# A change to a kernel

A Trainium2 kernel in raw Bass. Each change is traced through the code before it is run; then its result is given, and at the end why.

## The inputs

From the reference program:

~~~python
D_MODEL = 2048
BATCH = 1
SEQ = 256
DEPTH = 1
MIX_WIDTH = D_MODEL
ATTN_HEAD_DIM = 64
ATTN_WIDTH = MIX_WIDTH // 2
ATTN_HEADS = ATTN_WIDTH // ATTN_HEAD_DIM
DILATION_PATTERNS = ((128, 1), (512, 4), (2048, 16))
QBLK = 128
GLA_WIDTH = MIX_WIDTH - ATTN_WIDTH
GLA_HEADS = 4
GLA_KEY_WIDTH = GLA_WIDTH // 2
GLA_HEAD_DK = GLA_KEY_WIDTH // GLA_HEADS
GLA_HEAD_DV = GLA_WIDTH // GLA_HEADS
GLA_GATE_RANK = 16
GLA_GATE_TAU = 16.0
GLA_CHUNK = 64
FFN_HIDDEN = -(-(8 * D_MODEL) // (3 * 256)) * 256
REL_BUCKETS = 32
REL_MAX_DISTANCE = 1024
NORM_EPS = 1e-6
IN_SIZES = (ATTN_WIDTH, ATTN_WIDTH, ATTN_WIDTH,
            GLA_KEY_WIDTH, GLA_KEY_WIDTH, GLA_WIDTH, GLA_WIDTH, 2 * GLA_GATE_RANK)
IN_WIDTH = 3 * ATTN_WIDTH + 2 * GLA_KEY_WIDTH + 2 * GLA_WIDTH + 2 * GLA_GATE_RANK
RET_HEADS = 4
RET_QK_DIM = 64
RET_V_DIM = 128
RET_WIDTH = RET_HEADS * RET_V_DIM
RET_CHUNK = 128
RET_COLS = 2 * RET_HEADS * RET_QK_DIM + 2 * RET_WIDTH
RWKV_HEADS = 8
RWKV_A_RANK = 96
def setup_inputs(seed=0):
    out = dict(first_inputs(seed))
    for name, value in second_inputs(seed + 1).items():
        if name != "x":
            out[name + "_2"] = value
    return out
def setup_inputs(seed=0):
    import zlib
    import numpy as np
    out = dict(_drawn_inputs(seed))
    spreads = {}
    factors = {'attn_norm_w': 2.85,
     'gla_gate_b_fwd': 4.306,
     'gla_gate_b_bwd': 4.354,
     'gla_norm_w': 6.629,
     'ffn_norm_w': 3.98,
     'rwkv_w_up_2': 64.0,
     'rwkv_a0_2': 8.0,
     'rwkv_k_k_2': 200.0,
     'rwkv_k_a_2': 8.0,
     'rwkv_ln_w_2': 64.0,
     'rwkv_ln_b_2': 200.0,
     'ffn_conv_b_2': 31.779,
     'norm_mix_2': 4.142,
     'norm_ffn_2': 12.69}
    for name, (base, spread) in spreads.items():
        noise = np.random.default_rng([zlib.crc32(name.encode()), seed]).standard_normal(out[name].shape)
        drawn = base * np.exp(spread * noise) if base else spread * noise
        out[name] = __import__('jax').numpy.asarray(drawn.astype(out[name].dtype))
    for name, factor in factors.items():
        out[name] = (out[name] * factor).astype(out[name].dtype)
    return out
~~~

## The kernel

This version passes the check below. Parts that the changes do not touch are left out, as marked.

~~~python
from contextlib import ExitStack
import math
import numpy as np
import concourse.bass as bass
from concourse import mybir
ALU = mybir.AluOpType
ACT = mybir.ActivationFunctionType
AX = mybir.AxisListType.X
F32 = mybir.dt.float32
R32 = mybir.dt.float32r
ds = bass.ds
P = 128
S = 256
ST = S // P
D = 2048
# ... lines 16 to 23 left out
GRANK = 16
# ... lines 25 to 35 left out
CH = 64
NCH = S // CH
LOADS = 4
UK, UN = 4, 512
# ... lines 40 to 97 left out
class Kit:
    def __init__(self, nc, ctx, ins, at):
        self.nc, self.ins, self.at = nc, ins, at
# ... lines 101 to 120 left out
        self.stat = sb("stat", [P, 64])
        self.modT = sb("modT", [P, 2 * KT])
        self.modcols = sb("modcols", [P, 6 * D // P])
        self.ps = ctx.enter_context(nc.psum_tensor("ps", [P, 8, 512], F32))
        self.weights_in = [self.sem(f"weights_in{i}") for i in range(LOADS)]
        self.w_hi, self.w_lo, self.a_hi, self.a_lo = (
            self.sem(n) for n in ("weights_hi", "weights_lo", "act_hi", "act_lo"))
        self.ada_w = [self.sem("ada_w0"), self.sem("ada_w1")]
        self.ada_acc, self.ada_sum, self.ada_out = (self.sem("ada_" + n) for n in ("acc", "sum", "out"))
        self.weights_used = self.sem("weights_used")
        self.pair_free = [self.sem(f"pair_free{i}") for i in range(2)]
        self.dve_order = self.sem("dve_order")
        self.act_order = self.sem("act_order")
        self.loaded = self.sem("loaded")
        self.x_added, self.added = self.sem("x_added"), 0
        self.down_sums, self.down_out = self.sem("down_sums"), 0
# ... lines 137 to 175 left out
    def cols(self, name, k):
        return self.col[:, COLS[name] + k:COLS[name] + k + 1]
    def dve(self, ins):
        self.dve_steps += 1
        ins.then_inc(self.dve_order, 1)
        self.nc.vector.wait_ge(self.dve_order, self.dve_steps)
# ... lines 182 to 185 left out
def flat(ap):
    return ap.rearrange("p a b -> p (a b)")
def load(kit, sp, l, i, src, split=None):
    if l >= LOADS:
        sp.wait_ge(kit.w_lo, (2 * (l - LOADS) + 2 if split is None else split) + 16 * i)
# ... lines 191 to 201 left out
def split_hi(kit, act, n, i, m=None):
    m = n if m is None else m
    act.wait_ge(kit.weights_in[(m // 2) % LOADS], 16 * (m // (2 * LOADS) + 1) + 32 * i)
    if n >= SPLITS:
        act.wait_ge(kit.weights_used, n - SPLITS + 1 + 16 * i)
    raw = raw_half(kit, m)
    kit.nc.scalar.activation(kit.slots(n, i)[0], raw, ACT.Copy).then_inc(kit.w_hi, 1)
def split_lo(kit, dve, n, i, m=None):
    dve.wait_ge(kit.w_hi, n + 1 + 16 * i)
    raw = raw_half(kit, n if m is None else m)
    hi, lo = kit.slots(n, i)
    kit.nc.vector.tensor_tensor(lo, raw, hi.bitcast(F32), ALU.subtract).then_inc(kit.w_lo, 1)
def multiply_block(kit, pe, x, form, j, n0, i, use, mid=None):
# ... lines 215 to 218 left out
    for u in range(8):
        n = n0 + u
        w_hi, w_lo = kit.slots(n, i)
        pe.wait_ge(kit.w_lo, n + 1 + 16 * i)
        for kk in range(2):
            k = 2 * u + kk
            a = kk * UN
            for m in range(3):
                for q in ((0, 1) if form == "rows" else (0, 2, 1, 3)):
# ... lines 228 to 240 left out
                    ins = nc.tensor.matmul(out, lhsT=lhsT, rhs=rhs, start=start and m == 0,
                                           stop=(k == KT - 1 and m == 2), skip_group_check=True)
        ins.then_inc(kit.weights_used, 1)
        if mid and u == 0:
            mid()
def run_turns(eng, start, turns, body):
# ... lines 247 to 249 left out
    elif turns - start == 1:
        body(start)
def bring_root(kit, col=33):
    kit.nc.scalar.activation(kit.stat[:, col:col + 1], kit.c("ones")[:, 0:1], ACT.Sqrt)
def rms_root(kit, act, r):
    act.wait_ge(kit.n_mean, r + 1)
    kit.nc.scalar.activation(kit.stat[:, 19:20], kit.stat[:, 19:20], ACT.Sqrt).then_inc(kit.n_rms, 1)
class Final:
    def __init__(self, kit, weight, down, wide, out):
# ... lines 259 to 264 stand in the diff
                                       ).then_inc(self.s_final, 1)
    def weighted(self, dve, t, n):
# ... lines 267 to 272 stand in the diff
        kit.nc.vector.reciprocal(stat[:, 20 + t:21 + t], stat[:, 18 + t:19 + t]).then_inc(kit.s_recip, 1)
        dve.wait_ge(kit.s_recip, 3 + t)
    def added(self, dve, n):
        kit, nc, stat = self.kit, self.kit.nc, self.kit.stat
        if n == 0:
            dve.wait_ge(kit.loaded, self.down.loaded)
            self.weighted(dve, 0, n)
        elif n == 2:
            dve.wait_ge(self.down.s_square, 3)
            kit.dve(nc.vector.tensor_reduce(stat[:, 16:17], stat[:, 0:3], AX, ALU.add))
            nc.vector.tensor_scalar(stat[:, 18:19], stat[:, 16:17], 1.0 / D, NORM_EPS, ALU.mult, ALU.add
# ... lines 284 to 303 stand in the diff
        kit.nc.scalar.activation(at, at, ACT.Sqrt).then_inc(kit.n_rms, 1)
    def scale(self, act, t):
        wide = self.wide[t][:, :]
        act.wait_ge(self.kit.s_recip, 3 + t)
        act.wait_ge(self.s_wide, 1 + t)
        self.kit.nc.scalar.activation(wide, wide, ACT.Copy, scale=self.kit.stat[:, 20 + t:21 + t]).then_inc(self.s_finals, 1)
# ... lines 310 to 315 stand in the diff
        x = self.kit.x
        sp.wait_ge(self.s_finals, 1)
# ... lines 318 to 330 stand in the diff
def spread(kit, out, col):
    return kit.nc.tensor.transpose(out, col.broadcast_to([P, P]), kit.c("ident"))
def turn_sums(kit, acc, bank):
    for q in range(8):
        step = kit.nc.tensor.transpose(kit.ps[:, bank + q // 4, (q % 4) * P:(q % 4 + 1) * P], acc[:, q * P:(q + 1) * P],
                                       kit.c("ident"))
    return step
def reduce_sums(kit, a, bank):
    return kit.nc.vector.tensor_reduce(kit.modcols[:, ds(a, 8)], kit.ps[:, bank:bank + 2, :].rearrange(
        "p b (q n) -> p (b q) n", n=P), AX, ALU.add)
def add_bias(kit, a, count):
    b = COLS["b_ada_2"] + a
    cols = kit.modcols[:, a:a + count]
    kit.dve(kit.nc.vector.tensor_tensor(cols, cols, kit.col[:, b:b + count], ALU.add))
class Ada:
    def __init__(self, kit, w, acc, free=None):
        self.kit, self.w, self.acc, self.free = kit, w, acc, free
    def load(self, sp, lead, j, m):
        kit = self.kit
# ... lines 350 to 359 left out
        nc, kit = self.kit.nc, self.kit
# ... lines 361 to 373 left out
    def sums(self, pe, lead, j, bank=6):
        nc, kit = self.kit.nc, self.kit
# ... lines 376 to 382 left out
    def turned(self, pe, lead, j, bank=6):
        kit = self.kit
# ... lines 385 to 388 left out
    def reduced(self, dve, lead, j, bank=6):
        kit = self.kit
        dve.wait_ge(kit.ada_sum, lead + j)
        reduce_sums(kit, 8 * (lead - 1) + 8 * j, bank).then_inc(kit.ada_out, 1)
    def copy(self, dve, lead, j, bank=6):
        kit = self.kit
# ... lines 395 to 407 left out
def multiply_part(kit, pe, part, n, u, x_hi, x_lo, begun=None):
    nc, j = kit.nc, part.j
    w_hi, w_lo = kit.slots(n)
    per = UNIT // part.width
    for step in range(3 * per):
# ... lines 413 to 424 left out
        for q in ((0, 1) if part.form == "rows" else (0, 2, 1, 3)):
# ... lines 426 to 437 left out
            ins = nc.tensor.matmul(out, lhsT=lhsT, rhs=rhs, start=start and m == 0, stop=ends and m == 2,
                                   skip_group_check=True)
    ins.then_inc(kit.weights_used, 1)
def small_vectors(kit):
    ins = kit.ins
# ... lines 443 to 473 left out
class FirstMixer:
# ... lines 475 to 483 left out
        self.kit, self.mem, ins = kit, mem, kit.ins
# ... lines 485 to 509 left out
        for half in range(2):
# ... lines 511 to 525 left out
        kit.units = n
        kit.pairs = counts
# ... lines 528 to 571 left out
        self.R = t("token_scale", 112, [P, S])
        self.sc = t("attn_sc", 105, [P, 3, 4, ST])
        self.last = t("gla_last", 105.25, [P, 2, GH * NCH])
# ... lines 575 to 604 left out
    def sync(self, sp):
        kit, ins, nc = self.kit, self.kit.ins, self.kit.nc
# ... lines 607 to 611 left out
        for c in range(4):
            if c < 2:
                raw = kit.raw[:, c, :].rearrange("p (k n) -> p k n", k=UK)
                for h in range(2):
                    cols = slice(c * UN + h * UN // 2, c * UN + (h + 1) * UN // 2)
# ... lines 617 to 620 left out
            else:
                cols = slice(c * UN, (c + 1) * UN)
# ... lines 623 to 635 left out
        for l in range(4, len(srcs)):
# ... lines 637 to 657 left out
            if l == 52:
                sp.wait_ge(self.s_O, GH)
                for c in range(4):
                    cols = slice(c * UN, (c + 1) * UN)
# ... lines 662 to 668 left out
        kit = self.kit
# ... lines 670 to 672 left out
        elif k in (2, 6, 8, 12):
# ... lines 674 to 683 left out
        kit, nc = self.kit, self.kit.nc
# ... lines 685 to 716 left out
    def turn_pack(self, pe, n):
        kit = self.kit
        if n:
            pe.wait_ge(self.s_col, n)
        _, w, _ = self.packs[n]
# ... lines 722 to 728 left out
        kit, nc, ps = self.kit, self.kit.nc, self.kit.ps
# ... lines 730 to 800 left out
    def logits(self, pe, h):
        kit, nc, ps = self.kit, self.kit.nc, self.kit.ps
# ... lines 803 to 808 left out
        q, k, _ = self.qkv[h // 8]
# ... lines 810 to 817 left out
        kit, nc, ps = self.kit, self.kit.nc, self.kit.ps
# ... lines 819 to 827 left out
        kit, nc, ps = self.kit, self.kit.nc, self.kit.ps
# ... lines 829 to 844 left out
        bank, half = {(0, 0): (5, 0), (1, 1): (5, 1), (1, 0): (6, 0), (0, 1): (6, 1), (0, 2): (4, 0), (1, 2): (7, 0)}[d, n]
# ... lines 846 to 849 left out
        return self.kit.nc.tensor.matmul(self.update(d, n), lhsT=self.krow[pb:pb + CH, d, t, h * GK:(h + 1) * GK],
                                         rhs=self.gv[pb:pb + CH, t, h * GV:(h + 1) * GV], start=True, stop=True)
    def gla_products(self, pe, h):
        kit, nc, ps = self.kit, self.kit.nc, self.kit.ps
# ... lines 854 to 884 left out
        kit, nc, ps = self.kit, self.kit.nc, self.kit.ps
# ... lines 886 to 891 left out
        for both in zip(lower, upper):
# ... lines 893 to 899 left out
        kit = self.kit
# ... lines 901 to 904 left out
        kit, nc = self.kit, self.kit.nc
# ... lines 906 to 920 left out
        kit, nc, ps = self.kit, self.kit.nc, self.kit.ps
        stat = kit.stat
# ... lines 923 to 1033 left out
        kit, nc = self.kit, self.kit.nc
        half = int(p.name[-1]) * UN
# ... lines 1036 to 1050 left out
        kit = self.kit
# ... lines 1052 to 1056 left out
        kit, nc = self.kit, self.kit.nc
# ... lines 1058 to 1072 left out
    def pack_out(self, dve, n):
        _, w, at = self.packs[n]
        dve.wait_ge(self.s_packT, n + 1)
        self.kit.nc.vector.tensor_copy(self.kit.col[:, at:at + w], self.kit.ps[:, 6, 0:w]).then_inc(self.s_col, 1)
    def scaled_out(self, dve, p):
        kit, nc = self.kit, self.kit.nc
# ... lines 1079 to 1085 left out
        R = self.R[:, :].unsqueeze(1).broadcast_to([P, 4, S])
# ... lines 1087 to 1096 left out
        kit, nc = self.kit, self.kit.nc
# ... lines 1098 to 1103 left out
    def vector_side(self, dve, n):
        kit, nc, ps, stat = self.kit, self.kit.nc, self.kit.ps, self.kit.stat
# ... lines 1106 to 1121 left out
        if n == self.STACK + 1:
            lo = slice(2 * 2 * GRANK, P)
# ... lines 1124 to 1176 left out
        for half in range(2):
# ... lines 1178 to 1197 left out
        kit, nc = self.kit, self.kit.nc
# ... lines 1199 to 1201 left out
        kit, nc, ps = self.kit, self.kit.nc, self.kit.ps
# ... lines 1203 to 1214 left out
    def gates(self, dve, n):
        kit, nc = self.kit, self.kit.nc
        A, B, G, last = self.A, self.B, self.G, self.last
# ... lines 1218 to 1257 left out
        kit, nc, ps = self.kit, self.kit.nc, self.kit.ps
# ... lines 1259 to 1274 left out
        kit, nc = self.kit, self.kit.nc
# ... lines 1276 to 1282 left out
        kit, nc = self.kit, self.kit.nc
# ... lines 1284 to 1301 left out
    def glu_hi(self, act, n):
        kit, nc, stat = self.kit, self.kit.nc, self.kit.stat
# ... lines 1304 to 1311 left out
        if off < 2 and 0 <= c < 4:
            for k in range(4 * c + 2 * off, 4 * c + 2 * off + 2):
                act.wait_ge(self.s_g2T, k + 1)
                nc.scalar.activation(self.x_hi2[:, k, :], kit.ps[:, 4 + k % 4, 0:S], ACT.Identity,
                                     scale=kit.cols("ffn_norm_w", k)).then_inc(self.s_g2hi, 1)
# ... lines 1317 to 1319 left out
        if n == self.R2 + 4:
            act.wait_ge(self.s_R, 2)
            nc.scalar.activation(self.R[:, :], kit.ps[:, 7, 0:S], ACT.Copy).then_inc(self.s_Rout, 1)
    def glu_lo(self, dve, n):
        kit, nc, stat = self.kit, self.kit.nc, self.kit.stat
# ... lines 1325 to 1342 left out
class Glu:
    def __init__(self, kit, mixer, ada, act_out, tmp, w_gate, w_up, head_next):
        self.kit, self.mixer, self.ada, self.tmp, self.head_next = kit, mixer, ada, tmp, head_next
        self.w_gate, self.w_up, self.outf = w_gate, w_up, flat(act_out)
        self.first, self.uses, self.lead = kit.units, list(kit.pairs), kit.ada_groups
# ... lines 1348 to 1351 left out
        kit.units = self.first + 16 * self.turns
        kit.pairs = [u + self.turns for u in self.uses]
        self.down = None
# ... lines 1355 to 1363 left out
        kit, first = self.kit, self.first
# ... lines 1365 to 1375 left out
    def tensor(self, pe):
        kit, mixer, first, uses = self.kit, self.mixer, self.first, self.uses
        x = mixer.x_hi2, mixer.x_lo2
        def body(i, j, _, summed):
            mid = (lambda: self.ada.turned(pe, self.lead, j)) if summed else None
            if isinstance(i, int) and i == 0:
                for pair in range(2):
                    part = Part("T", None, 0, pair, 8, ())
                    pe.wait_ge(kit.pair_free[pair], uses[pair] + 1)
                    for u in range(8):
# ... lines 1386 to 1388 left out
                        pe.wait_ge(kit.w_lo, n + 1)
# ... lines 1390 to 1399 left out
        kit, first = self.kit, self.first
# ... lines 1401 to 1411 left out
    def vector(self, dve):
        kit, nc, first, uses = self.kit, self.kit.nc, self.first, self.uses
        R = self.mixer.R[:, :].unsqueeze(1).broadcast_to([P, 4, S])
        by_token = lambda ap: ap.rearrange("p (m s) -> p m s", m=4)
        pair = lambda j: by_token(flat(kit.ps[:, 2 * j:2 * j + 2, :]))
        def body(i, j, half, summed):
            for s in range(16):
# ... lines 1419 to 1426 left out
                if s == 8:
                    if begun:
                        dve.wait_ge(self.mixer.s_Rout, 2)
                    dve.wait_ge(kit.weights_used, first + 8 + 16 * i)
                    nc.vector.tensor_tensor(by_token(self.tmp), pair(0), R, ALU.mult).then_inc(kit.pair_free[0], 1)
            if half is None:
                self.down.first_lo(dve)
            dve.wait_ge(kit.weights_used, first + 16 + 16 * i)
            nc.vector.tensor_tensor(pair(1), pair(1), R, ALU.mult).then_inc(self.s_up, 1)
            dve.wait_ge(self.s_up, 1 + i)
            dve.wait_ge(self.s_silu, 1 + i)
            nc.vector.tensor_tensor(self.outf[:, ds(4 * S * i, 4 * S)], self.tmp, flat(kit.ps[:, 2:4, :]), ALU.mult
                                    ).then_inc(kit.pair_free[1], 1)
        self.in_turns(dve, body)
class Down:
    def __init__(self, kit, w, w_tiles, actT, head_next, final_w, final_src, ring, gate=None, ada=None, accs=(),
                 weighted=None, ext=None):
        self.kit, self.w, self.w_tiles, self.actT, self.head_next = kit, w, w_tiles, actT, head_next
        self.final_w, self.final_src, self.gate, self.ada, self.accs = final_w, final_src, gate, ada, accs
        self.hi, self.lo = ring
# ... lines 1447 to 1455 stand in the diff
            self.s_y = kit.sem("x_weighted")
        self.s_square = kit.sem("square_sums" if weighted else "square_sums_2")
        self.final = self.next = None
        self.ext = ext
        self.lead = kit.ada_groups
        kit.ada_groups += len(accs)
        self.pairs = list(kit.pairs)
# ... lines 1463 to 1468 stand in the diff
        if self.accs:
            for k in range(self.w_tiles - 4):
                body(k, 0)
            return
        lead, turns = self.w_tiles % 8, self.w_tiles // 8
        for k in range(lead):
            body(k, 0)
# ... lines 1476 to 1478 left out
        for k in range(self.w_tiles - 8, self.w_tiles - 4):
            body(k, 0)
    def order(self, p):
        at = 2 * self.w_tiles - 8
        return divmod(p, 2) if p < at else (self.w_tiles - 4 + (p - at) % 4, (p - at) // 4)
    def source(self, p):
        if p >= 2 * self.w_tiles:
            return self.first + p
        k, half = self.order(p)
        return self.first + 2 * k + half
    def tail(self):
        return range(2 * self.w_tiles - 8, 2 * self.w_tiles)
    def sync(self, sp):
        kit, first, w_tiles = self.kit, self.first, self.w_tiles
        sp.wait_ge(kit.ada_sum, self.lead)
        sp.dma_start(self.final_w[:, :], self.final_src).then_inc(kit.loaded, 16)
# ... lines 1495 to 1516 left out
    def tensor(self, pe):
        kit, nc, first, w_tiles = self.kit, self.kit.nc, self.first, self.w_tiles
        R = len(self.hi)
        def unit(p, k, half, i):
            n = first + p
            w_hi, w_lo = kit.slots(n, i)
# ... lines 1523 to 1526 left out
            pe.wait_ge(kit.w_lo, n + 1 + 16 * i)
            for t in ((1, 0) if begun else range(ST)):
# ... lines 1529 to 1531 left out
                for m in range(3):
                    for q in range(2):
                        wh, wl = (x[:, q * UN:(q + 1) * UN] for x in (w_hi, w_lo))
                        lhsT, rhs = ((h, wh), (h, wl), (l, wh))[m]
                        ins = nc.tensor.matmul(kit.ps[:, 4 * t + 2 * half + q, :], lhsT=lhsT, rhs=rhs,
                                               start=(k == 0 and m == 0), stop=ends and m == 2, skip_group_check=True)
            ins.then_inc(kit.weights_used, 1)
# ... lines 1539 to 1542 left out
        tail = self.tail()
        def products(p, t, quarters):
            k, half = self.order(p)
            w_hi, w_lo = self.slot(p)
            h, l = (x[k % R][:, t * P:(t + 1) * P] for x in (self.hi, self.lo))
            for m, (lhsT, w) in enumerate(((h, w_hi), (h, w_lo), (l, w_hi))):
                for q in quarters:
# ... lines 1550 to 1555 stand in the diff
            ins = products(p, 0, range(2))
            if p in (tail[3], tail[7]):
                ins.then_inc(kit.down_sums, 1)
        for p in tail[:4]:
            products(p, 1, range(2)).then_inc(kit.weights_used, 1)
# ... lines 1561 to 1568 stand in the diff
            return tuple(w[:, x, :] for w in self.ext)
        return self.kit.slots(self.first + p)
    def tail_hi(self, act, p):
        kit, n, m = self.kit, self.first + p, self.source(p)
        x = p - (2 * self.w_tiles - 4)
# ... lines 1574 to 1576 left out
        if x == 0:
            act.wait_ge(kit.a_lo, self.k_lo + self.w_tiles)
        act.wait_ge(kit.weights_in[(m // 2) % LOADS], 16 * (m // (2 * LOADS) + 1))
        kit.nc.scalar.activation(self.ext[0][:, x, :], raw_half(kit, m), ACT.Copy).then_inc(kit.w_hi, 1)
    def next_hi(self, act, u):
        kit, n = self.kit, self.first + 2 * self.w_tiles + u
        act.wait_ge(kit.weights_in[(n // 2) % LOADS], 16 * (n // (2 * LOADS) + 1))
        act.wait_ge(kit.weights_used, self.first + 2 * self.w_tiles - 4)
        kit.nc.scalar.activation(kit.slots(n)[0], raw_half(kit, n), ACT.Copy).then_inc(kit.w_hi, 1)
    def tail_lo(self, dve, p):
        kit, n, m = self.kit, self.first + p, self.source(p)
# ... lines 1588 to 1591 left out
        hi, lo = (w[:, x, :] for w in self.ext)
        dve.wait_ge(kit.w_hi, n + 1)
        kit.nc.vector.tensor_tensor(lo, raw_half(kit, m), hi.bitcast(F32), ALU.subtract).then_inc(kit.w_lo, 1)
    def ada_sums(self, pe, a, q0=0, q1=8):
        kit = self.kit
# ... lines 1597 to 1604 left out
        kit, count, a = self.kit, len(self.accs), 8 * self.lead
# ... lines 1606 to 1611 left out
    def first_hi(self, act):
        for k in range(4):
            self.kit.nc.scalar.activation(self.hi[k], self.act_tile(k, 0), ACT.Copy).then_inc(self.kit.a_hi, 1)
# ... lines 1615 to 1617 left out
    def lo_tile(self, dve, k, i):
        kit, R = self.kit, len(self.hi)
# ... lines 1620 to 1624 left out
    def scalar(self, act):
        kit, nc, first, w_tiles = self.kit, self.kit.nc, self.first, self.w_tiles
        R = len(self.hi)
        def tile(k, i):
            if k >= 4:
                act.wait_ge(kit.weights_used, first + max(0, 2 * (k - R) + 2) + 16 * i)
            nc.scalar.activation(self.hi[k % R], self.act_tile(k, i), ACT.Copy).then_inc(kit.a_hi, 1)
# ... lines 1632 to 1650 left out
    def squares(self, act, n):
        kit, nc, at = self.kit, self.kit.nc, n
        a, b, t = self.ENDS[n]
        act.wait_ge(kit.x_added, self.added + n + 1)
        nc.scalar.activation(self.sums_of(n), kit.x[:, t, a:b], ACT.Square, accum_out=kit.stat[:, at:at + 1]
                             ).then_inc(self.s_square, 1)
        if self.weighted:
            y, junk = self.weighted
            act.wait_ge(self.s_y, n + 1)
            nc.scalar.activation(junk[:, t, a:b], y[:, t, a:b], ACT.Square, accum_out=kit.stat[:, 6 + at:7 + at]
                                 ).then_inc(self.s_square, 1)
    def vector(self, dve):
        kit, nc, first, w_tiles = self.kit, self.kit.nc, self.first, self.w_tiles
# ... lines 1664 to 1667 left out
        def unit(p, i, tail=False):
            if tail:
# ... lines 1670 to 1672 left out
            if steps:
                units = 2 * w_tiles - 15
# ... lines 1675 to 1677 left out
        def body(k, i):
            for p in (2 * k, 2 * k + 1):
                unit(p, i)
            self.lo_tile(dve, k + 4, i)
        self.in_turns(dve, body)
# ... lines 1683 to 1688 stand in the diff
                split_lo(kit, dve, first + 2 * w_tiles, 0)
            if self.final:
# ... lines 1691 to 1705 stand in the diff
        nc.vector.tensor_tensor(x, sums, x, ALU.add).then_inc(kit.x_added, 1)
        if self.weighted:
            dve.wait_ge(kit.loaded, self.loaded)
            dve.wait_ge(kit.x_added, self.added + n + 1)
            nc.vector.tensor_tensor(self.weighted[0][:, t, a:b], x, self.final_w[:, a:b], ALU.mult
                                    ).then_inc(self.s_y, 1)
class Turned:
    PIECES = (0, UN // 2), (UN // 2, UN), (UN, 2 * UN), (2 * UN, 3 * UN), (3 * UN, 4 * UN)
    def __init__(self, kit, rows, scaled, r, x_hi, x_lo, tmp, mod):
        self.kit, self.rows, self.scaled, self.r = kit, rows, scaled, r
        self.x_hi, self.x_lo, self.tmp, self.mod = x_hi, x_lo, tmp, mod
        self.before, self.pieces = KT * kit.turned, len(self.PIECES) * kit.turned
# ... lines 1718 to 1726 left out
        self.kit.nc.scalar.activation(out, src, ACT.Copy, scale=r).then_inc(self.kit.s_scaled[0], 1)
    def scale_early(self, act):
        kit = self.kit
# ... lines 1730 to 1737 left out
        kit = self.kit
        for n, (a, _) in enumerate(self.PIECES):
# ... lines 1740 to 1749 left out
        kit = self.kit
        pe.wait_ge(kit.s_scaled[0], self.pieces + 2)
        kit.nc.tensor.transpose(kit.ps[:, 4 + k, 0:P], self.scaled[0][:, 0, k * P:(k + 1) * P], kit.c("ident"))
    def hi(self, act, k):
        kit, nc, m = self.kit, self.kit.nc, self.mod
# ... lines 1755 to 1760 left out
    def lo(self, dve, k):
        kit, nc, m = self.kit, self.kit.nc, self.mod
# ... lines 1763 to 1771 left out
def wait_parts(kit, pe, turned, n, kk, m):
    if m == 0:
        pe.wait_ge(kit.s_xhi, turned.before + kk + 1)
        pe.wait_ge(kit.w_hi, n + 1)
    elif m == 1:
        pe.wait_ge(kit.s_xlo, turned.before + kk + 1)
    else:
        pe.wait_ge(kit.w_lo, n + 1)
def multiply_tiles(kit, pe, part, n, u, x_hi, x_lo, begun=None):
    nc, j = kit.nc, part.j
    w_hi, w_lo = kit.slots(n)
    spans = part.spans or [(q * P, (q + 1) * P) for q in range(4)]
    for step in range(6):
# ... lines 1785 to 1790 left out
        for q in ((0, 1) if part.form == "rows" else (0, 2, 1, 3)):
# ... lines 1792 to 1803 left out
            ins = nc.tensor.matmul(out, lhsT=lhsT, rhs=rhs, start=start and m == 0, stop=ends and m == 2,
                                   skip_group_check=True)
    ins.then_inc(kit.weights_used, 1)
class SecondMixer:
# ... lines 1808 to 1814 left out
    def __init__(self, kit, base, y, down):
        self.kit, ins = kit, kit.ins
        self.down, self.weighted, self.squares_in = down, down.s_y, down.s_square
# ... lines 1818 to 1832 left out
        for half in range(2):
# ... lines 1834 to 1836 left out
        for half, groups in enumerate(((2, 0), (3, 1))):
# ... lines 1838 to 1842 left out
        self.first = kit.units
# ... lines 1844 to 1852 left out
        kit.units = self.first + n
        kit.pairs = counts
# ... lines 1855 to 1860 left out
        (self.s_ups, self.s_mix, self.s_code, self.s_z, self.s_sw, self.s_sa, self.s_gate, self.s_gout,
         self.s_t1, self.s_G, self.s_Gm, self.s_eG, self.s_eGm) = (
            sem(n) for n in ("ups_in", "unmixed", "codes", "low_products", "decay_gate", "a_gate", "gate",
# ... lines 1864 to 1895 left out
        scaled = [t(f"m2_scaled{c}", 68 + 4 * c, [P, ST, UN]) for c in range(4)]
# ... lines 1897 to 1906 left out
        self.v, self.gate, self.bonus = t("rw_v", 80, T4), t("rw_gate", 84, T4), t("rw_bonus", 88, T4)
# ... lines 1908 to 1944 left out
        for half, at in enumerate(self.MOBA):
# ... lines 1946 to 1958 left out
    def sync(self, sp):
        kit, ins, nc = self.kit, self.kit.ins, self.kit.nc
# ... lines 1961 to 1968 left out
        for l in range(4, len(srcs)):
# ... lines 1970 to 1995 left out
            if l == 54:
                sp.wait_ge(self.s_rwout, 1)
                for c in range(4):
                    cols = slice(c * UN, (c + 1) * UN)
# ... lines 2000 to 2006 left out
    def tensor(self, pe):
        kit, nc = self.kit, self.kit.nc
# ... lines 2009 to 2017 left out
        for p in self.parts:
# ... lines 2019 to 2021 left out
            for u in range(p.units):
# ... lines 2023 to 2037 left out
                hi, lo = zip(*(self.unit_operand(p, u, kk) for kk in range(2)))
# ... lines 2039 to 2043 left out
        for u in range(p.units):
            hi, lo = zip(*(self.unit_operand(p, u, kk) for kk in range(2)))
            self.last_units(p, u, hi, lo, 1)
    def last_units(self, p, u, hi, lo, t):
        kit = self.kit
        w_hi, w_lo = kit.slots(self.first + p.start + u)
# ... lines 2050 to 2060 left out
    def unit_operand(self, p, u, kk):
        k = 2 * u + kk
        if p.name.startswith("out0"):
            hi, lo = self.mout[k] if k < 4 else (self.ohi[:, k - 4, :], self.olo[:, k - 4, :])
        elif p.name.startswith("out1"):
            hi, lo = self.mout[4 + k] if k < 4 else (self.yhi[:, k - 4, :], self.ylo[:, k - 4, :])
        else:
            hi, lo = self.x_hi[:, k, :], self.x_lo[:, k, :]
# ... lines 2069 to 2086 left out
        kit, stat = self.kit, self.headstat[:, 1, :]
# ... lines 2088 to 2096 left out
        kit, nc, ps = self.kit, self.kit.nc, self.kit.ps
# ... lines 2098 to 2202 left out
        kit, nc, ps = self.kit, self.kit.nc, self.kit.ps
# ... lines 2204 to 2217 left out
    def products(self, pe, kind):
        kit, nc, ps = self.kit, self.kit.nc, self.kit.ps
        lhs, rhs = ((self.bet, self.kap), (self.kap, self.bet), (self.kt, self.kap), (self.bet, self.rt),
                    (self.kt, self.rt))[kind]
        if kind < 2:
            pe.wait_ge(self.s_rows, 6 + 2 * kind)
        elif kind == 2:
            pe.wait_ge(self.s_ev, 2)
        elif kind == 4:
            pe.wait_ge(self.s_ev, 3)
        base = (6, 4)[kind % 2]
        for t in range(ST):
            for m in range(4):
                o = t * 4 * CH + m * CH
                for par in range(2):
                    hb = RWN * par
                    for c, rows in enumerate(self.CHUNKS):
                        a = t * P + c * CH
                        ins = nc.tensor.matmul(ps[self.x_rows(c, par, t) if kind == 1 else rows, base + par, o:o + CH],
                                               lhsT=lhs[hb:hb + RWN, m, a:a + CH], rhs=rhs[hb:hb + RWN, m, a:a + CH],
                                               start=True, stop=True)
        ins.then_inc(self.s_pr, 1)
# ... lines 2240 to 2251 left out
        kit, nc, ps = self.kit, self.kit.nc, self.kit.ps
# ... lines 2253 to 2263 left out
        bank, a = ((4, 0), (5, 0), (5, 0), (5, 4 * CH))[2 * g + t]
# ... lines 2265 to 2271 left out
        bank, a = ((6, 0), (7, 0), (7, 0), (7, 2 * CH))[2 * g + t]
# ... lines 2273 to 2295 left out
        both = behind is not None and behind < 8
# ... lines 2297 to 2327 left out
        kit, nc, ps = self.kit, self.kit.nc, self.kit.ps
# ... lines 2329 to 2346 left out
        kit, nc, ps = self.kit, self.kit.nc, self.kit.ps
# ... lines 2348 to 2369 left out
        kit, nc, ps = self.kit, self.kit.nc, self.kit.ps
# ... lines 2371 to 2755 left out
    def added_out(self, dve, p):
# ... lines 2757 to 2761 left out
        sums = kit.ps[:, 2 * p.j:2 * p.j + 2, :]
# ... lines 2763 to 2766 left out
    def added_last(self, dve, t):
# ... lines 2768 to 2773 left out
        sums, x = kit.ps[:, 2 * p.j + t, :], kit.x[:, t, p.col:p.col + UN]
# ... lines 2775 to 2839 left out
    def rwkv_solve(self, dve, n):
# ... lines 2841 to 2843 left out
        products = lambda bank: flat(ps[:, bank:bank + 2, :]).rearrange("p (k c) -> p k c", c=CH)
        X, XT = every(self.X[:, :, :, :]), every(self.XT[:, :, :, :])
# ... lines 2846 to 2866 left out
        if step is not None:
# ... lines 2868 to 2871 left out
            if step < 8 and g == 0:
                for t in range(ST):
                    X = self.block_half(self.X[:, 0, t, :], step, 0)
                    nc.vector.tensor_tensor(X, X, blocks(ps[:, 6 + t, 0:2 * CH]), ALU.subtract)
            elif step < 8:
                X = self.block_half(whole(self.X), step, 0)
# ... lines 2878 to 2993 left out
    def moba(self, dve, n):
# ... lines 2995 to 3021 left out
        if h is not None:
            dve.wait_ge(self.s_mhi, h + 1)
            hi, lo = self.mout[h]
# ... lines 3025 to 3029 left out
class ConvGlu:
    BEGUN, GROUP = 6, 38
    def __init__(self, kit, base, mixer, w, head_next):
# ... lines 3033 to 3037 left out
        scaled = [t(f"conv_scaled{c}", at, [P, ST, UN]) for c, at in enumerate((60, 32, 36, 92))]
# ... lines 3039 to 3127 left out
    def scalar(self, act):
# ... lines 3129 to 3135 left out
        def body(i):
            for j in range(2):
                for u in range(8):
# ... lines 3139 to 3145 left out
                    if (j, u) == (1, 3):
                        act.wait_ge(kit.pair_free[0], uses[0] + 2 + i)
                        nc.scalar.activation(flat(y[:, 0, :, :]), flat(y[:, 0, :, :]), ACT.Silu).then_inc(self.s_silu, 1)
# ... lines 3149 to 3151 left out
                act.wait_ge(kit.weights_used, first + 8 * (j + 1) + 16 * i)
# ... lines 3153 to 3224 left out
def program(nc, ins, at, out):
    with ExitStack() as ctx:
# ... lines 3227 to 3252 left out
        lo = [t(f"down_lo{n}", a, [P, S], R32)[:, :] for n, a in enumerate((104, 105, 110, 111))]
        down = Down(kit, ins["w_down"][0], F1 // P, actT, second_head, fin, ins["final_norm_w"].partition_broadcast(P),
                    (tiles("down_hi", 44) + [first.x_hi2[:, k, :] for k in range(8)],
                     lo + [first.x_lo2[:, k, :] for k in range(8)]), ada=ada, accs=accs,
                    weighted=(y, junk), ext=spare("down", 0))
        glu.down = down
        with nc.Block() as block:
            @block.gpsimd
            def _(pool):
                pool.wait_ge(kit.weights_used, down.first)
                pool.wait_ge(kit.w_hi, down.first + AHEAD)
                pool.wait_ge(kit.pair_free[1], down.pairs[1] + 1)
                pool.wait_ge(kit.loaded, 16)
                kit.clear_sems()
            second = SecondMixer(kit, base, y, down)
            conv = ConvGlu(kit, base, second, ins["w_ffn_up_2"][0], wide_head(ins["w_ffn_down_2"][0]))
            fin2 = t("final_w2", 60, [P, D])
            down2 = Down(kit, ins["w_ffn_down_2"][0], F2 // P, conv.actT, None, fin2,
                         ins["norm_final_2"].partition_broadcast(P),
                         (tiles("down2_hi", 88) + ring(conv.x_hi), tiles("down2_lo", 68) + ring(conv.x_lo)),
                         conv.gate, ext=spare("down2", 20))
# ... lines 3274 to 3279 stand in the diff
                glu.sync(sp)
                down.sync(sp)
                kit.wait_cleared(sp)
                second.sync(sp)
                conv.sync(sp)
                down2.sync(sp)
                final.sync(sp)
            @block.tensor
            def _(pe):
                first.tensor(pe)
                glu.tensor(pe)
                down.tensor(pe)
                kit.wait_cleared(pe)
                second.tensor(pe)
                conv.tensor(pe)
                down2.tensor(pe)
            @block.scalar
            def _(act):
                first.scalar(act)
                glu.scalar(act)
                down.scalar(act)
                kit.wait_cleared(act)
                second.scalar(act)
                conv.scalar(act)
                down2.scalar(act)
                final.scalar(act)
            @block.vector
            def _(dve):
                first.vector(dve)
                glu.vector(dve)
                down.vector(dve)
                kit.wait_cleared(dve)
                second.vector(dve)
                conv.vector(dve)
                down2.vector(dve)
                final.vector(dve)
# ... lines 3316 to 3333 left out
~~~

## The check

Each version is built for the chip and then run in the instruction-level simulator with its race detector on. The run must end, and the outputs must be finite and agree with the reference within bounds. A version can fail by a data race, a semaphore race, a deadlock, NaN or inf, wrong values, a read of memory that it has not written, or a refusal by the build. The simulator fills memory that was never written with NaN and refuses most reads of bytes that still belong to an earlier tile.

## Change 1, to the kernel above

~~~diff
--- before.py
+++ after.py
@@ -259,6 +259,7 @@
         self.kit, self.weight, self.down, self.wide, self.out = kit, weight, down, wide, out
         self.s_wide, self.s_final, self.s_finals = kit.sem("final_weighted"), kit.sem("final_rows"), kit.sem("final_wide")
         self.s_stored = kit.sem("stored")
+    LAST = (2 * UN, 2 * UN + UN // 2), (2 * UN + UN // 2, 3 * UN + UN // 2), (3 * UN + UN // 2, 4 * UN)
     def scaled(self, dve, t, a, b):
         nc, x = self.kit.nc, self.kit.x[:, t, a:b]
         nc.vector.scalar_tensor_tensor(x, x, self.kit.stat[:, 20 + t:21 + t], self.weight[:, a:b], ALU.mult, ALU.mult
@@ -267,6 +268,11 @@
         dve.wait_ge(self.kit.x_added, self.down.added + n + 1)
         self.kit.nc.vector.tensor_tensor(self.wide[t][:, :], self.kit.x[:, t, 0:2 * UN], self.weight[:, 0:2 * UN], ALU.mult
                                          ).then_inc(self.s_wide, 1)
+    def pool(self, pool):
+        pool.wait_ge(self.kit.loaded, self.down.loaded)
+        pool.wait_ge(self.kit.x_added, self.down.added + 4)
+        pool.tensor_tensor(self.wide[1][:, :], self.kit.x[:, 1, 0:2 * UN], self.weight[:, 0:2 * UN], ALU.mult
+                           ).then_inc(self.s_wide, 1)
     def recip(self, dve, t):
         kit, stat = self.kit, self.kit.stat
         dve.wait_ge(kit.n_rms, 2 + t)
@@ -284,20 +290,18 @@
                                     ).then_inc(kit.n_mean, 1)
             self.recip(dve, 0)
             self.scaled(dve, 0, 2 * UN, 4 * UN)
-        elif n == 4:
-            self.weighted(dve, 1, 3)
-        elif n == 5:
-            dve.wait_ge(self.down.s_square, 5)
-            kit.dve(nc.vector.tensor_reduce(stat[:, 17:18], stat[:, 3:5], AX, ALU.add))
+        elif n == 6:
+            dve.wait_ge(self.down.s_square, 6)
+            kit.dve(nc.vector.tensor_reduce(stat[:, 17:18], stat[:, 3:6], AX, ALU.add))
             kit.dve(nc.vector.tensor_scalar(stat[:, 17:18], stat[:, 17:18], 1.0 / D, NORM_EPS, ALU.mult, ALU.add))
     def vector(self, dve):
         kit, nc, stat = self.kit, self.kit.nc, self.kit.stat
-        dve.wait_ge(self.down.s_square, 6)
-        nc.vector.scalar_tensor_tensor(stat[:, 19:20], stat[:, 5:6], 1.0 / D, stat[:, 17:18], ALU.mult, ALU.add
+        dve.wait_ge(self.down.s_square, 7)
+        nc.vector.scalar_tensor_tensor(stat[:, 19:20], stat[:, 6:7], 1.0 / D, stat[:, 17:18], ALU.mult, ALU.add
                                        ).then_inc(kit.n_mean, 1)
         self.recip(dve, 1)
-        for q in (2, 3):
-            self.scaled(dve, 1, q * UN, (q + 1) * UN)
+        for a, b in self.LAST:
+            self.scaled(dve, 1, a, b)
     def root(self, act, t):
         kit, at = self.kit, self.kit.stat[:, 18 + t:19 + t]
         act.wait_ge(kit.n_mean, 2 + t)
@@ -310,6 +314,8 @@
     def scalar(self, act):
         self.root(act, 1)
         self.scale(act, 1)
+        act.wait_ge(self.s_finals, 2)
+        self.store(act, 1, 0, 2 * UN, self.wide[1][:, :])
     def store(self, sp, t, a, b, src):
         sp.dma_start(self.out[0, t * P:(t + 1) * P, a:b], src).then_inc(self.s_stored, 16)
     def sync(self, sp):
@@ -318,13 +324,10 @@
         self.store(sp, 0, 0, 2 * UN, self.wide[0][:, :])
         sp.wait_ge(self.s_final, 1)
         self.store(sp, 0, 2 * UN, 4 * UN, x[:, 0, 2 * UN:4 * UN])
-        sp.wait_ge(self.s_final, 2)
-        self.store(sp, 1, 2 * UN, 3 * UN, x[:, 1, 2 * UN:3 * UN])
-        sp.wait_ge(self.s_finals, 2)
-        self.store(sp, 1, 0, 2 * UN, self.wide[1][:, :])
-        sp.wait_ge(self.s_final, 3)
-        self.store(sp, 1, 3 * UN, 4 * UN, x[:, 1, 3 * UN:4 * UN])
-        sp.wait_ge(self.s_stored, 16 * 5)
+        for n, (a, b) in enumerate(self.LAST):
+            sp.wait_ge(self.s_final, 2 + n)
+            self.store(sp, 1, a, b, x[:, 1, a:b])
+        sp.wait_ge(self.s_stored, 16 * 6)
 def keep_busy(kit, count, bank=7, col=0):
     for _ in range(count):
         kit.nc.tensor.transpose(kit.ps[:, bank, col:col + P], kit.c("ident"), kit.c("ident"))
@@ -1447,9 +1450,11 @@
         self.first, self.k_lo = kit.units, kit.act_splits
         kit.act_splits += w_tiles
         self.last = head_next is None
+        if self.last:
+            self.ENDS = self.ENDS[:5] + ((3 * UN, 3 * UN + UN // 2, 1), (3 * UN + UN // 2, 4 * UN, 1))
         self.added, self.out = kit.added, kit.down_out
         kit.added += len(self.ENDS)
-        kit.down_out += 3
+        kit.down_out += 4 if self.last else 3
         self.loaded = kit.loads(1)
         self.weighted = weighted
         if weighted:
@@ -1463,6 +1468,8 @@
         kit.units = self.first + 2 * w_tiles
     ENDS = tuple((a, b, t) for t in range(ST) for a, b in ((0, 2 * UN), (2 * UN, 3 * UN), (3 * UN, 4 * UN)))
     def sums_of(self, n):
+        if n > 4 and self.last:
+            return self.kit.ps[:, n - 5, 0:UN // 2]
         a, b, t = self.ENDS[n]
         return flat(self.kit.ps[:, 4 * t + a // UN:4 * t + b // UN, :])
     def in_turns(self, eng, body):
@@ -1550,6 +1557,15 @@
                     ins = nc.tensor.matmul(kit.ps[:, 4 * t + 2 * half + q, :], lhsT=lhsT, rhs=w[:, q * UN:(q + 1) * UN],
                                            start=False, stop=k == w_tiles - 1 and m == 2, skip_group_check=True)
             return ins
+        def halves(p, c):
+            k, half = self.order(p)
+            w_hi, w_lo = self.slot(p)
+            cols = slice(UN + c * UN // 2, UN + (c + 1) * UN // 2)
+            h, l = (x[k % R][:, P:2 * P] for x in (self.hi, self.lo))
+            for m, (lhsT, w) in enumerate(((h, w_hi), (h, w_lo), (l, w_hi))):
+                ins = nc.tensor.matmul(kit.ps[:, c, 0:UN // 2], lhsT=lhsT, rhs=w[:, cols], start=p == tail[4] and m == 0,
+                                       stop=k == w_tiles - 1 and m == 2, skip_group_check=True)
+            return ins
         for p in tail:
             pe.wait_ge(kit.a_lo, self.k_lo + self.order(p)[0] + 1)
             pe.wait_ge(kit.w_lo, first + p + 1)
@@ -1561,8 +1577,16 @@
         for p in tail[4:]:
             ins = products(p, 1, (0,))
         ins.then_inc(kit.down_sums, 1)
-        for p in tail[4:]:
-            products(p, 1, (1,)).then_inc(kit.weights_used, 1)
+        if self.last:
+            pe.wait_ge(self.s_square, 1)
+            for p in tail[4:]:
+                ins = halves(p, 0)
+            ins.then_inc(kit.down_sums, 1)
+            for p in tail[4:]:
+                halves(p, 1).then_inc(kit.weights_used, 1)
+        else:
+            for p in tail[4:]:
+                products(p, 1, (1,)).then_inc(kit.weights_used, 1)
     def slot(self, p):
         x = p - (2 * self.w_tiles - 4)
         if x >= 0:
@@ -1683,6 +1707,8 @@
         for p in self.tail():
             if p + AHEAD < 2 * w_tiles:
                 unit(p, 0, True)
+            if self.last and p == 2 * w_tiles - 6:
+                self.add_begun(dve)
         for n in range(len(self.ENDS)):
             self.add(dve, n)
             if n == 4 and not self.last:
@@ -1691,15 +1717,20 @@
                 self.final.added(dve, n)
             elif n == 2:
                 self.next.recip_early(dve)
+    def add_begun(self, dve):
+        kit, nc, sums, x = self.kit, self.kit.nc, self.kit.ps[:, 7, :], self.kit.x[:, 1, 3 * UN:4 * UN]
+        dve.wait_ge(kit.weights_used, self.first + 2 * self.w_tiles - 8)
+        kit.dve(nc.vector.tensor_tensor(sums, sums, self.gate[:, 3 * UN:4 * UN], ALU.mult))
+        kit.dve(nc.vector.tensor_tensor(x, sums, x, ALU.add))
     def add(self, dve, n):
         kit, nc = self.kit, self.kit.nc
         a, b, t = self.ENDS[n]
         if n == 3:
             dve.wait_ge(kit.weights_used, self.first + 2 * self.w_tiles - 4)
-        elif n == 5:
+        elif n == len(self.ENDS) - 1:
             dve.wait_ge(kit.weights_used, self.first + 2 * self.w_tiles)
         else:
-            dve.wait_ge(kit.down_sums, self.out + (1, 2, 2, 0, 3)[n])
+            dve.wait_ge(kit.down_sums, self.out + (1, 2, 2, 0, 3, 4)[n])
         sums, x = self.sums_of(n), kit.x[:, t, a:b]
         if self.gate is not None:
             kit.dve(nc.vector.tensor_tensor(sums, sums, self.gate[:, a:b], ALU.mult))
@@ -3274,6 +3305,9 @@
             conv.down, down.next, second.next = down2, second, conv
             final = Final(kit, fin2, down2, [t(f"final_wide{n}", 8 + 4 * n, [P, 2 * UN]) for n in range(ST)], out)
             down2.final = final
+            @block.gpsimd
+            def _(pool):
+                final.pool(pool)
             @block.sync
             def _(sp):
                 first.sync(sp)
~~~

### Trace

**1. Hunks, in order.**
- `Final.LAST`: three column spans, (1024,1280), (1280,1792), (1792,2048).
- `Final.pool`: Pool writes `wide[1]`, reads `x[:,1,0:1024]` and `weight`, waits `loaded` and `x_added`, increments `s_wide`.
- `Final.added`: the `n == 4` and `n == 5` arms become `n == 6`; stat columns 3:6 to 17.
- `Final.vector`: `s_square` 7, stat column 6, three `scaled` calls.
- `Final.scalar`: a store issued from ACT after `s_finals` 2.
- `Final.sync`: three stores, `s_stored` 16*6.
- `Down.__init__`: seven `ENDS` for the last Down; `down_out` grows by 4.
- `sums_of`: n 5 and 6 go to banks 0 and 1, 256 columns.
- `halves` and the PE tail: banks 0 and 1, a wait on `s_square`, one more `down_sums`.
- `add_begun`: DVE on bank 7 and `x[:,1,1536:2048]`.
- `add`: remapped waits.
- `program`: a second gpsimd body.

**2. Which Down is altered.** `self.last = head_next is None` is true only for `down2`, whose head argument is `None`. Instance `ENDS` has five old entries plus (1536,1792,1) and (1792,2048,1), so seven. `kit.added += len(self.ENDS)` follows the assignment. The first Down keeps class `ENDS` and its indices 0 to 5; its n = 5 is `len(self.ENDS) - 1`, so its last wait is unchanged.

**3. PE products: is any partial sum lost?** Tail units are p = 2w-8..2w-1. By `order`, the first four are half 0 and the last four half 1, with k = w-4..w-1 each time. The first loop, t = 0, writes banks 0,1 and then 2,3. `products(p, 1, range(2))` writes banks 4,5; `products(p, 1, (0,))` writes bank 6. The old last loop wrote bank 7; now `halves` covers weight columns 512+256c to 512+256(c+1). These are output columns 1536+256c, the same columns as `ENDS[5+c]`. Bank 7 therefore holds all k < w-4 and banks 0/1 hold k ≥ w-4. Together they make the full sum, once each.

The start flag is `start=p == tail[4] and m == 0`, once per c and in a different bank per c. On the PSUM page of the Trainium skill, such a matmul clears bits over the whole 2 KiB bank; nothing else is being accumulated in bank 0 or 1 then.

**4. Are banks 0 and 1 free when `halves` begins?** Their users are DVE `add(0)` and ACT `squares(0)`, whose junk output is `sums_of(0)`, banks 0 and 1. PE does `pe.wait_ge(self.s_square, 1)`; the first increment is on `squares(0)`, which waited for `x_added` from `add(0)`. So both are complete. `down2` has its own semaphore, "square_sums_2", because `weighted` is None.

For the second half, DVE starts `add(5)` in bank 0 after `down_sums` out+4, while PE writes bank 1. `squares(5)` writes bank 0 after `add(5)`. `add(6)` waits `weights_used` first+2w, after PE's last matmul. No same-bank pair overlaps.

**5. `down_sums` and `weights_used` values.** Increments are at tail[3], tail[7], after bank 6, and after `halves(.,0)`: 1, 2, 3, 4. The tuple (1,2,2,0,3,4) gives n=0→1, 1→2, 2→2, 4→3, 5→4; n=3 uses `weights_used` 2w-4, reached after the four half-0 increments; n=6 uses 2w. The counts agree.

**6. Does PE's new wait close a cycle?** `squares(0)` needs `add(0)`, which needs `down_sums` 1 from tail[3], before the PE wait. DVE reaches `add(0)` after its tail splits, which PE's tail products also need. At n = 2 DVE waits `s_square` 3, needing adds 0 to 2, which need only `down_sums` 2, already issued by PE. No cycle appears there.

**7. `add_begun`.** It runs after the loop step p = 2w-6 and waits `weights_used` first+2w-8. PE gets there with units below 2w-8 only, whose low splits DVE has already issued; `lo_tile(k + 4)` ran for all k up to w-5, so all activations are split too. PE matmuls complete in order, so bank 7 is final. From then on no printed PE line touches bank 7 (step 3). The `keep_busy` default is bank 7; no call to it is printed in Down.

Values: x becomes x + g·S1 in 1536:2048, then `add(5)` and `add(6)` add g·S2 in two 256-column parts. Each DVE step of `add_begun` goes through `kit.dve`, which waits for completion. Each VectorE instruction has one PSUM input, as the PSUM page requires, and writes fp32. The filling of `self.gate` lies in left-out lines; the old first use was only slightly later on the same queue.

**8. Squares and the mean.** `squares(n)` writes stat column n, now up to 6. Column 6 was used by the first Down's weighted sums, an earlier phase. `added` at n = 6 waits `s_square` 6, so columns 3, 4, 5 are ready; `vector` waits 7 and adds column 6 divided by D. The sum over 1024+512+256+256 is the whole row. The ACT loop that calls `squares` is in left-out, unchanged lines; whether it runs over `len(self.ENDS)` cannot be seen. A fixed six would leave `s_square` at 6 and hang.

**9. Pool.** `x_added` at added+4 comes from `add(3)`, which finishes `x[:,1,0:1024]`. Later writers of x start at column 1024 or above, so the read is stable; ACT only reads there. `loaded` covers `weight`. Operands are fp32 in SBUF, legal for GpSimd.

Could `wide[1]`, at 12 KiB, still be in use? The old writer came after `down_sums` 3; Pool comes after `weights_used` 2w-4 through `add(3)`. Between those two points PE runs only bank 6 products, whose operands the old code still read afterwards for bank 7. They cannot lie under `wide[1]`.

**10. `s_wide` has two engines incrementing.** `scale(0)` waits 1, `scale(1)` waits 2. Can Pool's increment stand in for DVE's? Pool goes after `add(3)`'s increment. DVE issued `weighted(0)` at n = 0, long before; the VectorE page states the next op does not start until the pipe empties, and DVE also waits through later `kit.dve` steps. The value 1 thus comes from `weighted(0)`, 2 from Pool.

**11. The gpsimd body.** The first one ends in `clear_sems`; Pool's new waits follow it on the same queue. `x_added` is not among the waits before that clear, and DVE uses the same `down.added` and `down.loaded` numbers. How `Block` treats a second body for one engine is not printed.

**12. Stores.** `s_final` runs 1, then 2, 3, 4 for `LAST`; SP waits 2+n. ACT's store follows `s_finals` 2, after `scale(1)` completes. Six stores give 96 = 16*6, the only wait on `s_stored`. The spans and 0:1024 tile each row once. ACT may issue plain DMAs.

**13. Weighing.** No printed line gives a fault. The riskiest access is `halves` overwriting banks 0 and 1, closed by `pe.wait_ge(self.s_square, 1)`. Remaining doubt lies in the unseen ACT loop and the second gpsimd body. The forecast is that the version passes.

Verdict before the run: it passes the check (chance of passing: 80 in 100).

### Result

The version passed the check. It also gave the right result on a Trainium2 chip.

## Why change 1 passed

A near version failed with a data race:

~~~text
PsumBankConflict: PSUM bank conflict (core 0): DVE READ(ps) and the earlier PE WRITE(ps) both use PSUM bank 7, partitions 0-31, and nothing orders them: the earlier instruction is PE instruction #16801 and engine DVE is only synchronized with PE instructions through #16789.
Prior Instruction I-15553 :  PE Matmult out=[dt.float32@ps_set+3840:[[4096, 128], [1, 256]]] in=[dt.float32r@down2_last_hi_229_set+3840:[[4096, 128], [1, 256]], dt.float32r@down2_lo3_228_set+128:[[256, 128], [1, 128]]] start_tensor_calc=False stop_tensor_calc=True tile_size=(128, 128) tile_position=(0, 0)  update:S[weights_used]++1
[cut]
~~~

From that version to this one (the hunks that bear on the fault; 3 others are left out):

~~~diff
--- before.py
+++ after.py
@@ -1466,6 +1469,8 @@
     ENDS = tuple((a, b, t) for t in range(ST) for a, b in ((0, 2 * UN), (2 * UN, 3 * UN), (3 * UN, 4 * UN)))
     def sums_of(self, n):
+        if n > 4 and self.last:
+            return self.kit.ps[:, n - 5, 0:UN // 2]
         a, b, t = self.ENDS[n]
-        return flat(self.kit.ps[:, 4 * t:4 * t + 4, :])[:, a:b]
+        return flat(self.kit.ps[:, 4 * t + a // UN:4 * t + b // UN, :])
     def in_turns(self, eng, body):
         if self.accs:
@@ -1559,6 +1564,6 @@
             h, l = (x[k % R][:, P:2 * P] for x in (self.hi, self.lo))
             for m, (lhsT, w) in enumerate(((h, w_hi), (h, w_lo), (l, w_hi))):
-                ins = nc.tensor.matmul(kit.ps[:, 4 + 2 * half + 1, c * UN // 2:(c + 1) * UN // 2], lhsT=lhsT, rhs=w[:, cols],
-                                       start=False, stop=k == w_tiles - 1 and m == 2, skip_group_check=True)
+                ins = nc.tensor.matmul(kit.ps[:, c, 0:UN // 2], lhsT=lhsT, rhs=w[:, cols], start=p == tail[4] and m == 0,
+                                       stop=k == w_tiles - 1 and m == 2, skip_group_check=True)
             return ins
         for p in tail:
@@ -1574,4 +1579,5 @@
         ins.then_inc(kit.down_sums, 1)
         if self.last:
+            pe.wait_ge(self.s_square, 1)
             for p in tail[4:]:
                 ins = halves(p, 0)
@@ -1702,4 +1708,6 @@
             if p + AHEAD < 2 * w_tiles:
                 unit(p, 0, True)
+            if self.last and p == 2 * w_tiles - 6:
+                self.add_begun(dve)
         for n in range(len(self.ENDS)):
             self.add(dve, n)
@@ -1710,4 +1718,9 @@
             elif n == 2:
                 self.next.recip_early(dve)
+    def add_begun(self, dve):
+        kit, nc, sums, x = self.kit, self.kit.nc, self.kit.ps[:, 7, :], self.kit.x[:, 1, 3 * UN:4 * UN]
+        dve.wait_ge(kit.weights_used, self.first + 2 * self.w_tiles - 8)
+        kit.dve(nc.vector.tensor_tensor(sums, sums, self.gate[:, 3 * UN:4 * UN], ALU.mult))
+        kit.dve(nc.vector.tensor_tensor(x, sums, x, ALU.add))
     def add(self, dve, n):
         kit, nc = self.kit, self.kit.nc
~~~

The place most easily broken is the split of the last 512 columns in two, so that DVE adds the first 256 while PE still computes the second 256. The near version kept both parts in bank 7. Its `halves` wrote `c * UN // 2:(c + 1) * UN // 2` of that bank, and `sums_of` read the matching columns.

The message names a PE write at element 3840 = 7*512 + 256, 256 wide, with `update:S[weights_used]++1`: the `c` = 1 part. In the printed lines the DVE reader is named only by engine, bank and partitions; it is likely the gate multiply in `add` at n = 5, released by `down_sums` out+4. The columns are disjoint, yet the rule in the message and in the Trainium skill's PSUM page goes by bank and 32-partition quadrant.

This version writes `kit.ps[:, c, 0:UN // 2]`, so the parts lie in banks 0 and 1, and `sums_of` follows with `n - 5`. `pe.wait_ge(self.s_square, 1)` holds PE until `add(0)` and `squares(0)` have left those banks. `start=p == tail[4] and m == 0` begins each part afresh. The earlier partial sum stays in bank 7, and `add_begun` adds it to `x` after `weights_used` reaches first+2w-8, before any printed later use.

The trace in hindsight. Step 4 decided it: `s_square` 1 frees banks 0 and 1, and the two parts are in different banks when `add(5)` runs beside `halves(p, 1)`. Steps 3 and 7 carry the sum: bank 7 for k < w-4, banks 0 and 1 for the last four k. Recounts agree: 7 `ENDS`, `down_sums` 1 to 4, `s_stored` 96. The run proves no conclusion of a step false, but the reason in step 9 is not exact: the bank 6 products read `w[:, 0:UN]` and the old bank 7 products read `w[:, UN:2 * UN]`, so only the activation operands are the same bytes, and the old order alone does not show that the first weight half is clear of `wide[1]`.

Step 10 leaned on the pipe emptying and left out the VectorE page's qualification that an op not held starts earlier. Step 8 left open the unseen ACT loop over `squares`, step 11 the second gpsimd body; the pass settles both for this version, and the chip run agrees.

To carry over. When an accumulation is split so that VectorE consumes one part while TensorE still writes another, check that the parts lie in different PSUM banks or quadrants, not just different columns. Then check that a wait frees each reused bank and that the partial sum left in the old bank is added once.
